# A change to a kernel

A Trainium2 kernel in Tile. Each change is traced through the code before it is run; then its result is given, and at the end why.

## The inputs

From the reference program:

~~~python
D_MODEL = 1024
BATCH = 1
SEQ = 512
DEPTH = 2
GRID_W = 64
CTX_LEN = 256
FOUR_GROUPS = 4
FOUR_GC = D_MODEL // 8
FOUR_WIDTH = FOUR_GROUPS * FOUR_GC
NA_HEADS = 8
NA_HEAD_DIM = D_MODEL // 16
NA_WIDTH = NA_HEADS * NA_HEAD_DIM
NA_WIN_ROWS = 8
NA_WIN_COLS = 16
POOL_SIZES = (2, 4, 8, 16)
POOL_GC = D_MODEL // len(POOL_SIZES)
MLP_HIDDEN = 4 * D_MODEL
N_MOD = 6
RMS_EPS = 1e-6
N_EVEN = (DEPTH + 1) // 2
N_ODD = DEPTH // 2
kernel_name = "hybrid_fnet_natten_pool_dit_block"
_drawn_inputs = setup_inputs
def setup_inputs(seed: int = 0) -> dict:
    key = jax.random.key(seed)
    ks = jax.random.split(key, 20)
    f32 = jnp.float32
    n = lambda k, s: jax.random.normal(k, s, f32)
    return {
        "x": n(ks[0], (BATCH, SEQ, D_MODEL)),
        "c": n(ks[1], (BATCH, D_MODEL)),
        "ctx": n(ks[2], (BATCH, CTX_LEN, D_MODEL)),
        "c_ctx": n(ks[3], (D_MODEL,)),
        "w_mod": n(ks[4], (DEPTH, D_MODEL, N_MOD * D_MODEL)) * D_MODEL ** -0.5,
        "b_mod": n(ks[5], (DEPTH, N_MOD * D_MODEL)) * 0.02,
        "norm1_g": 1.0 + 0.02 * n(ks[6], (DEPTH, D_MODEL)),
        "norm2_g": 1.0 + 0.02 * n(ks[7], (DEPTH, D_MODEL)),
        "w_in_even": n(ks[8], (N_EVEN, D_MODEL, FOUR_WIDTH + 3 * NA_WIDTH)) * D_MODEL ** -0.5,
        "w_four": n(ks[9], (N_EVEN, FOUR_GROUPS, FOUR_GC, FOUR_GC)) * FOUR_GC ** -0.5,
        "q_norm_g": 1.0 + 0.02 * n(ks[10], (N_EVEN, NA_HEAD_DIM)),
        "k_norm_g": 1.0 + 0.02 * n(ks[11], (N_EVEN, NA_HEAD_DIM)),
        "rpb": 0.1 * n(ks[12], (N_EVEN, NA_HEADS, 2 * NA_WIN_ROWS - 1, 2 * NA_WIN_COLS - 1)),
        "w_out_even": n(ks[13], (N_EVEN, FOUR_WIDTH + NA_WIDTH, D_MODEL)) * (FOUR_WIDTH + NA_WIDTH) ** -0.5,
        "w_pool": n(ks[14], (N_ODD, len(POOL_SIZES), POOL_GC, POOL_GC)) * POOL_GC ** -0.5,
        "pool_scale": 1.0 + 0.1 * n(ks[15], (N_ODD, D_MODEL)),
        "w_mlp1": n(ks[16], (DEPTH, D_MODEL, MLP_HIDDEN)) * D_MODEL ** -0.5,
        "w_mlp2": n(ks[17], (DEPTH, MLP_HIDDEN, D_MODEL)) * MLP_HIDDEN ** -0.5,
    }
def setup_inputs(seed=0):
    import zlib
    import numpy as np
    out = dict(_drawn_inputs(seed))
    spreads = {}
    factors = {'norm1_g': 6.137, 'norm2_g': 2.75, 'q_norm_g': 8.0, 'k_norm_g': 8.0, 'rpb': 8.0}
    for name, (base, spread) in spreads.items():
        noise = np.random.default_rng([zlib.crc32(name.encode()), seed]).standard_normal(out[name].shape)
        drawn = base * np.exp(spread * noise) if base else spread * noise
        out[name] = __import__('jax').numpy.asarray(drawn.astype(out[name].dtype))
    for name, factor in factors.items():
        out[name] = (out[name] * factor).astype(out[name].dtype)
    return out
~~~

## The kernel

This version passes the check below. Parts that the changes do not touch are left out, as marked.

~~~python
from contextlib import ExitStack
import numpy as np
import concourse.bass as bass
import concourse.tile as tile
from concourse import mybir
from concourse._compat import with_exitstack
F32 = mybir.dt.float32
F32R = mybir.dt.float32r
AF = mybir.ActivationFunctionType
ALU = mybir.AluOpType
AX = mybir.AxisListType
PSUM = bass.MemoryType.PSUM
DRAM = bass.MemoryType.DRAM
P = 128
D = 1024
KT = D // P
N = 512
L = 256
H = 8
HALF = 256
EPS = 1e-6
NEG = -1.0e30
C_ID = 0
C_ONE = 128
# ... lines 25 to 29 left out
def body(ctx: ExitStack, tc: tile.TileContext, x, c, cx, c_ctx, w_mod, b_mod, norm1_g, norm2_g,
         w_in, w_four, q_g, k_g, rpb, w_out, w_pool, pool_scale, w1, w2, kconst, kfour, kband, out):
    nc = tc.nc
    ctx.enter_context(tc.manual_schedule())
    cp = ctx.enter_context(tc.tile_pool(name="cp", bufs=1))
    tp = ctx.enter_context(tc.tile_pool(name="tp", bufs=4))
    pp = ctx.enter_context(tc.tile_pool(name="pp", bufs=1, space=PSUM))
    dp = ctx.enter_context(tc.tile_pool(name="dp", bufs=1, space=DRAM))
    PB = {"s": 3, "t": 2, "m": 3}
    uid = [0]
    def nm(s):
        uid[0] += 1
        return f"{s}_{uid[0]}"
    def small(s, w):
        return cp.tile([P, w], F32, tag=nm("c" + s), name=nm(s))
    def tmp(s, w, bufs=4):
        return tp.tile([P, w], F32, tag=f"{s}{w}", name=nm(s), bufs=bufs)
    def bank(tag, s):
        return pp.tile([P, 512], F32, tag=tag, name=nm(s), bufs=PB[tag])
    class Slots:
        def __init__(self, stack, name, sizes):
            self.p = stack.enter_context(tc.tile_pool(name=name, bufs=1))
            self.sizes = sizes
        def __call__(self, tag, s, dt=F32, shape=(P, 512)):
            return self.p.tile(list(shape), dt, tag=tag, name=nm(s), bufs=self.sizes[tag])
# ... lines 55 to 57 left out
    def later(fn, after=0.0):
        jobs.append((pe[0] + after, fn))
# ... lines 60 to 69 left out
    def split(src, hi, lo, eng=None):
        nc.scalar.copy(hi, src)
        (eng or nc.vector).tensor_tensor(lo, src, hi.bitcast(F32), op=ALU.subtract)
    def mm3(ps, lh, ll, rh, rl, start, stop):
        nc.tensor.matmul(ps, lh, rh, start=start, stop=False)
        nc.tensor.matmul(ps, lh, rl, start=False, stop=False)
        nc.tensor.matmul(ps, ll, rh, start=False, stop=stop)
        pe[0] += 3 * ps.shape[-1] / 2400.0
    hp = ctx.enter_context(tc.tile_pool(name="hp", bufs=1))
    HT = hp.tile([P, KT, N], F32, name="h")
    hT = [HT[:, k, :] for k in range(KT)]
    sil = small("sil", 16)
    mv = {}
    class Feed:
        def __init__(self, nr):
            self.nr = nr
            self.raws = Slots(ctx, "wr", {"wr": nr})
            self.items, self.loaded, self.out = [], 0, 0
            self.wait = {"w": [], "m": []}
            self.last, self.gap = 0.0, 2.5
# ... lines 90 to 95 stand in the diff
            self.lead = 4.0
            self.eng = None
            self.slow, self.lag, self.seen = False, [], set()
        def pool(self, stack, name, nh):
            self.halves.append([Slots(stack, name, {"wh": nh, "wl": nh}), nh])
        def w(self, key, src, a, b, role=None):
            self.items.append(["w", key, src, (P, a, b), None, 0.0, role])
        def add(self, it, src):
            nc.gpsimd.dma_start(it[4], src, accum_op=ALU.add)
            it[5] = pe[0] + 2.0
        def m(self, l, v):
            for k in range(KT):
# ... lines 108 to 117 stand in the diff
                it[4] = self.rows_raws[0]("wr", "wr", shape=it[3])
                nc.sync.dma_start(it[4], it[2])
                it[5] = pe[0]
                it.append("apart")
                self.wait["m"].append(it)
                self.rows_out += 1
        def load(self, n=None):
            while self.loaded < len(self.items) and (n is None or n > 0):
                it = self.items[self.loaded]
                role = it[6] if it[0] == "w" else None
                if role and role[0] in self.place:
                    before = self.place[role[0]]
                    it[4] = before[4]
                    if id(before) in self.chain:
                        self.chain[id(before)] = it
                        it[5] = 1e9
                    else:
                        self.add(it, it[2][0])
                elif self.out < self.nr:
                    it[4] = self.raws("wr", "wr", shape=it[3])
                    srcs = it[2] if role else [it[2]]
                    nc.sync.dma_start(it[4], srcs[0])
                    it[5] = pe[0]
                    for src in srcs[1:]:
                        self.add(it, src)
# ... lines 143 to 145 left out
                if role:
                    if role[1]:
                        self.place[role[0]] = it
                        self.chain[id(it)] = None
                    else:
                        self.place.pop(role[0], None)
                self.wait[it[0]].append(it)
                self.loaded += 1
# ... lines 154 to 156 left out
        def one(self, kind, auto=True, eng=None):
            if not self.wait[kind]:
                return False
            it = self.wait[kind][0]
            _, key, _, shape, raw, _ = it[0:6]
            if kind == "w":
# ... lines 163 to 165 left out
                if it[5] > 1e8:
                    self.lows()
                assert it[5] < 1e8
                h = max(room, key=lambda e: e[1])
                h[1] -= 1
                hi, lo = h[0]("wh", "wh", F32R, shape), h[0]("wl", "wl", F32R, shape)
                self.ready[key] = (hi, lo, h)
                self.wait[kind].pop(0)
                nc.scalar.copy(hi, raw)
                def low():
                    (eng or nc.vector).tensor_tensor(lo, raw, hi.bitcast(F32), op=ALU.subtract)
                    if id(it) in self.chain:
                        after = self.chain.pop(id(it))
# ... lines 179 to 184 left out
                if self.behind:
                    self.due.append((key, low))
                elif self.slow:
                    self.lag.append(low)
                else:
                    low()
            else:
                self.mac(key, raw)
                self.wait[kind].pop(0)
                if it[-1] == "apart":
                    self.rows_out -= 1
                else:
                    self.out -= 1
                if auto:
                    self.load()
            return True
        def lows(self):
            while self.due:
                self.due.pop(0)[1]()
# ... lines 204 to 210 stand in the diff
                        pass
                    elif pe[0] - self.last > self.gap:
                        self.one("m")
                        self.last = pe[0]
        def get(self, key):
            while self.lag and key not in self.seen:
                self.lag.pop(0)()
            self.seen.add(key)
            while key not in self.ready:
                r = self.one("w") or self.one("m")
                assert r, key
            if any(k == key for k, _ in self.due):
                self.lows()
            return self.ready[key][0:2]
        def done(self, key):
            self.ready.pop(key)[2][1] += 1
        def need(self, l, v):
            while (l, v) not in mv:
                if self.fin == (l, v):
                    self.finish()
                elif jobs:
                    jobs.pop(0)[1]()
# ... lines 233 to 239 stand in the diff
                self.acc = tp.tile([P, D], F32, tag="macc", name=nm("macc"), bufs=1)
                nc.vector.tensor_scalar(self.acc, w[:, 0, :], sil[:, k:k + 1], None, op0=ALU.mult)
            else:
                nc.vector.scalar_tensor_tensor(self.acc, w[:, 0, :], sil[:, k:k + 1], self.acc, op0=ALU.mult, op1=ALU.add)
# ... lines 244 to 249 stand in the diff
                return self.row(l, v)
            ps = bank("t", "pmv")
            for g in range(4):
                nc.tensor.matmul(ps[32 * g:32 * g + 32, 0:256], ones[:, 0:32], self.acc[:, 256 * g:256 * g + 256],
                                 start=True, stop=True, tile_position=(0, 32 * g))
            ms = tp.tile([P, 256], F32, tag="ms", name=nm("ms"), bufs=2)
            nc.vector.tensor_copy(ms, ps[:, 0:256])
            later(lambda: self.columns(l, v, ms), 7.0 if l or v == 5 else 1.5)
        def row(self, l, v):
            pss = [bank("t", "pmv") for _ in range(2)]
            for ps, hf in zip(pss, range(2)):
                nc.tensor.matmul(ps, ones, self.acc[:, 512 * hf:512 * hf + 512], start=True, stop=True)
            r = tp.tile([P, D], F32, tag="macc", name=nm("mrow"), bufs=1)
            nc.sync.dma_start(r, b_mod[l:l + 1, D * v:D * (v + 1)].to_broadcast([P, D]))
            for hf in range(2):
                cs = slice(512 * hf, 512 * hf + 512)
                nc.vector.tensor_tensor(r[:, cs], pss[hf], r[:, cs], op=ALU.add)
            mv[l, v] = r
        def columns(self, l, v, ms):
            pt = bank("t", "pmvt")
            for b in range(2):
                nc.tensor.transpose(pt[:, 128 * b:128 * b + 128], ms[:, 128 * b:128 * b + 128], ident)
            r = small(f"mv{l}{v}", 8)
# ... lines 273 to 278 stand in the diff
                nc.vector.scalar_tensor_tensor(r, r, 1.0, g1col[l], op0=ALU.add, op1=ALU.mult)
            if (l, v) == (1, 2):
                nc.vector.tensor_tensor(r, r, psc, op=ALU.mult)
            mv[l, v] = r
    W = Feed(5)
    W.pool(ctx, "wx", 5)
    O = Slots(ctx, "ox", {"o": 10})
    mix = ctx.enter_context(ExitStack())
    A = Slots(mix, "ax", {"a": 22})
    ph1 = mix.enter_context(ExitStack())
# ... lines 289 to 296 left out
    m0 = [it for v in (2, 4, 3, 5) for it in W.m(0, v)]
    m1 = [it for v in (1, 0, 2, 4, 3, 5) for it in W.m(1, v)]
    def some(src, n):
        for _ in range(n):
            if src:
                W.items.append(src.pop(0))
# ... lines 303 to 313 left out
    for hf in range(2):
        for mh in range(2):
            for q in range(2):
                W.w(("o", hf, mh, q), wof[:, 4 * hf + 2 * q:4 * hf + 2 * q + 2, 512 * mh:512 * (mh + 1)], 2, 512)
        some(m0, 0 if hf else 2)
# ... lines 319 to 324 left out
    ident = kc[:, C_ID:C_ID + P]
    ones = kc[:, C_ONE:C_ONE + P]
    rb = B("b", "rb", shape=(96, P))
    xn = [[B("b", "xn") for _ in range(2)] for _ in range(4)]
    for t in range(4):
        for hf in range(2):
            nc.sync.dma_start(xn[t][hf], x[0, t * P:(t + 1) * P, hf * 512:(hf + 1) * 512])
        if t == 0:
            nc.sync.dma_start(rb, b_mod.rearrange("l (t p) -> (l t) p", p=P))
    def chunk_load(j):
        res = []
        for q in range(4):
            for v in range(2):
                t = A("a", "wm", shape=(P, 2, 256))
                nc.sync.dma_start(t, w_mod[0, 256 * q:256 * (q + 1), D * v + 256 * j:D * v + 256 * (j + 1)].rearrange(
                    "(k p) n -> p k n", p=P))
                res.append(t)
# ... lines 342 to 344 left out
    ch.append(chunk_load(1))
    W.load(2)
    eps = small("eps", 1)
    nc.vector.memset(eps, EPS)
    sst = B("b", "sst", shape=(P, KT, 32))
    nc.gpsimd.memset(sst, 0.0)
    pc = bank("t", "pcol")
    nc.tensor.transpose(pc[:, 0:32], ra, ident[0:32, 0:32])
    ca = small("ca", 32)
    nc.vector.tensor_copy(ca, pc[:, 0:32])
    g1col = [ca[:, 16 + 8 * l:24 + 8 * l] for l in range(2)]
    se = small("se", 16)
# ... lines 357 to 359 left out
    warm = small("warm", 1)
    nc.scalar.activation(warm, eps, AF.Sqrt)
    nc.vector.tensor_tensor(sil, se, ca[:, 0:16], op=ALU.mult)
    nc.vector.tensor_copy(sst[:, :, 0:2], sil.rearrange("p (v k) -> p k v", v=2))
# ... lines 364 to 368 left out
    def rows(r, n):
        ps = bank("t", "prow")
        for j in range(n):
            nc.tensor.transpose(ps[:, j * P:(j + 1) * P], r[:, j:j + 1].to_broadcast([P, P]), ident)
        return ps
    def nat_squares(tiles):
        n = len(tiles)
        ss = tp.tile([P, 2, n], F32, tag=f"ssn{n}", name=nm("ssn"), bufs=1)
        for t in range(n):
            for hf in range(2):
                sq = B("b", "sq")
                nc.scalar.activation(sq, tiles[t][hf], AF.Square, accum_out=ss[:, hf, t:t + 1])
        return ss
    def nat_rstd(ss, n):
        nc.vector.tensor_tensor(ss[:, 0, :], ss[:, 0, :], ss[:, 1, :], op=ALU.add)
        return rstd_cols(ss[:, 0, :], n, D)
    ssx = nat_squares(xn)
    for t in range(4):
        if t == 3:
            rsx = nat_rstd(ssx, 4)
        for g in range(2):
            ps = bank(("t", "m")[g], "pxt")
            for k in range(4):
                nc.tensor.transpose(ps[:, k * P:(k + 1) * P], xn[t][g][:, k * P:(k + 1) * P], ident)
            dst, src = HT[:, 4 * g:4 * g + 4, t * P:(t + 1) * P], ps.rearrange("p (k n) -> p k n", k=4)
            if t < 3:
                nc.vector.tensor_copy(dst, src)
            else:
                nc.scalar.copy(dst, src)
        if t == 0:
            pb = bank("t", "pcol")
            nc.tensor.transpose(pb[:, 0:96], rb, ident[0:96, 0:96])
            cb = small("cb", 96)
            nc.vector.tensor_copy(cb, pb[:, 0:96])
    def bcol(l, v):
        return cb[:, 48 * l + 8 * v:48 * l + 8 * v + 8]
    nt = []
    def make_nt(n):
        for _ in range(n):
            nt.append(B("b", "nt"))
            nc.vector.tensor_tensor(nt[-1], hT[len(nt) - 1], rx, op=ALU.mult)
    md = [cp.tile([P, 2, 2, 2], F32, name=f"md{j}") for j in range(4)]
    def mod_mm(ps, j, ms):
        for m in ms:
            for g in range(4):
                v, k = g % 2, 2 * m + g // 2
                nc.tensor.matmul(ps[32 * g:32 * g + 32, 0:256], sst[:, k, :], ch[j][2 * m + v][:, k % 2, :],
                                 start=(m == 0), stop=(m == 3), tile_position=(0, 32 * g))
    def mod_out(ps):
        ms = tp.tile([P, 256], F32, tag="ms", name=nm("ms"), bufs=2)
        nc.vector.tensor_copy(ms, ps[:, 0:256])
        return ms
    def mod_sum(j):
        ps = bank("t", "pmod")
        mod_mm(ps, j, range(4))
        return mod_out(ps)
    def mod_cols(j, ms):
        pt = bank("t", "pmodt")
        for b in range(2):
            nc.tensor.transpose(pt[:, 128 * b:128 * b + 128], ms[:, 128 * b:128 * b + 128], ident)
        t = md[j]
        v = pt[:, 0:256].rearrange("p (b g e) -> p b g e", b=2, g=4)
        nc.vector.tensor_tensor(t, v[:, :, 0:2, 0:2], cb[:, 0:16].rearrange("p (v b) -> p b v", v=2)[:, 2 * j:2 * j + 2, :]
                                .unsqueeze(3).to_broadcast([P, 2, 2, 2]), op=ALU.add)
        nc.vector.tensor_tensor(t, t, v[:, :, 2:4, 0:2], op=ALU.add)
        nc.vector.scalar_tensor_tensor(t[:, :, 1, :], t[:, :, 1, :], 1.0,
                                       g1col[0][:, 2 * j:2 * j + 2].unsqueeze(2).to_broadcast([P, 2, 2]),
                                       op0=ALU.add, op1=ALU.mult)
# ... lines 437 to 443 left out
    uh, ul = [None] * KT, [None] * KT
    def make_u(k):
# ... lines 446 to 448 left out
        nc.vector.tensor_scalar(to_tiles(u), from_grid(nt[k]), sc, sh, op0=ALU.mult, op1=ALU.add)
        nc.vector.tensor_tensor(ul[k], u, uh[k].bitcast(F32), op=ALU.subtract)
    def u_mm(ps, piece, k, t):
        hi, lo = piece
        ts = slice(t * P, (t + 1) * P)
        mm3(ps, uh[k][:, ts], ul[k][:, ts], hi[:, k % 2, :], lo[:, k % 2, :], k == 0, k == KT - 1)
# ... lines 455 to 466 left out
    nc.vector.tensor_copy(rx, rows(rsx, 4))
# ... lines 468 to 471 left out
    ch.append(chunk_load(2))
# ... lines 473 to 475 left out
    def step(j, between=None):
# ... lines 477 to 487 left out
        if j < 3:
            ms = mod_sum(j + 1)
            if j == 0:
                ch.append(chunk_load(3))
        for t in range(4):
            u_mm(kps[t], kp, 2 * j + 1, t)
            if t == 0 and j < 3:
                mod_cols(j + 1, ms)
# ... lines 496 to 512 left out
    for t in range(2):
        for hf in range(2):
            cn[t][hf] = A("a", "cn")
            nc.sync.dma_start(cn[t][hf], cx[0, t * P:(t + 1) * P, hf * 512:(hf + 1) * 512])
# ... lines 517 to 536 left out
        for sq, ps in zip(res, pss):
# ... lines 538 to 549 left out
    def normed(dst, ps, r, t):
        nc.vector.tensor_tensor(heads(dst), heads(ps), r[:, t * H:(t + 1) * H].unsqueeze(2).to_broadcast([P, H, 64]),
                                op=ALU.mult)
    def stacked(ps, r, t):
# ... lines 554 to 556 left out
        for a in range(2):
            s = O("o", "ks", F32R, (P, 4, 2, 64))
            src = heads(kn)[:, 4 * a:4 * a + 4, :]
            nc.scalar.copy(s[:, :, 0, :], src)
            nc.gpsimd.tensor_tensor(s[:, :, 1, :], src, s[:, :, 0, :].bitcast(F32), op=ALU.subtract)
            res.append(s)
# ... lines 563 to 565 left out
    def k_columns(h):
        ps = bank("t", "pkt")
        for t in range(4):
            s = ks[t][h // 4][:, h % 4].rearrange("p a d -> p (a d)")
            nc.tensor.transpose(ps[:, t * P:(t + 1) * P], s.bitcast(F32), ident)
# ... lines 571 to 575 left out
    def kc_columns(h2):
        ps = bank("t", "pkc")
        for b in range(2):
            h = 2 * h2 + b
            for t in range(2):
                s = kcs[t][h // 4][:, h % 4].rearrange("p a d -> p (a d)")
                nc.tensor.transpose(ps[:, b * L + t * P:b * L + (t + 1) * P], s.bitcast(F32), ident)
# ... lines 583 to 590 left out
    def uc_a(k2):
        ps = bank("t", "pct")
        for b in range(2):
            k = 2 * k2 + b
            for t in range(2):
                nc.tensor.transpose(ps[:, b * L + t * P:b * L + (t + 1) * P],
                                    cn[t][k // 4][:, (k % 4) * P:(k % 4 + 1) * P], ident)
        tm = B("b", "tm", shape=(P, 2, L))
        nc.vector.tensor_tensor(tm, ps.rearrange("p (b n) -> p b n", b=2), rc[:, 0:L].unsqueeze(1).to_broadcast([P, 2, L]),
# ... lines 600 to 628 left out
    W.gap = 1e9
# ... lines 630 to 639 left out
    W.gap = 2.0
# ... lines 641 to 658 left out
        later(lambda h=h: k_columns(h), 2.0)
# ... lines 660 to 674 left out
    for t, ps in enumerate(ctx_proj("v", "mm")):
# ... lines 676 to 681 left out
        later(lambda h2=h2: kc_columns(h2), 7.0)
# ... lines 683 to 701 left out
    def channels(g, fe, fo):
# ... lines 703 to 710 left out
        later(lambda: positions(g, fa, fs), 2.0)
# ... lines 712 to 723 left out
    for g in range(4):
        ps = bank("m", "pf")
        for k in range(KT):
            hi, lo = W.get(("f", k // 2))
            mm3(ps, hi[:, k % 2, g * P:(g + 1) * P], lo[:, k % 2, g * P:(g + 1) * P], uh[k], ul[k], k == 0, k == KT - 1)
# ... lines 729 to 738 left out
    def bias_tables(tb, t1, t2):
        for var, (dst, lo, w) in enumerate(((t2[:, 0:256], 16, 32), (t1[:, 0:384], 0, 48), (t2[:, 256:512], 0, 32))):
            nj = w // 16
            mk = kc[:, C_MASK + 48 * var + lo:C_MASK + 48 * var + lo + w]
            nc.gpsimd.tensor_tensor(
                dst.rearrange("p (j r c) -> p j r c", j=nj, r=8),
                tb[:, 0:384].rearrange("p (r x) -> p r x", x=48)[:, :, lo:lo + w].rearrange("p r (j c) -> p j r c", j=nj),
                mk.rearrange("p (j c) -> p j c", j=nj).unsqueeze(2).to_broadcast([P, nj, 8, 16]), op=ALU.add)
        return [t2[:, 0:256], t1[:, 0:384], t1[:, 0:384], t2[:, 256:512]]
    def spread(h, qd, ts):
        for t in ts:
            nc.gpsimd.tensor_copy(qd[:, t], qn[t][:, 64 * h:64 * h + 64].unsqueeze(1).to_broadcast([P, 2, 64]))
# ... lines 751 to 753 left out
    for t in range(4):
        if t == 3:
            flush()
        ps = bank("m", "pq")
        for k in range(KT):
# ... lines 759 to 774 left out
    def out_mm(ps, hf, d, ks, src, c0, c1):
        oh, ol = src
        mm = d % 4
        for k in ks:
            hi, lo = W.get(("o", hf, d // 4, k // 2))
            mm3(ps[:, 0:c1 - c0], hi[:, k % 2, mm * P:(mm + 1) * P], lo[:, k % 2, mm * P:(mm + 1) * P],
                oh[k][:, c0:c1], ol[k][:, c0:c1], k == 0, k == 3)
    def add_h(d, ps, gate, c0, c1, p0=0):
        nc.vector.scalar_tensor_tensor(hT[d][:, c0:c1], ps[:, p0:p0 + c1 - c0], gate[:, d:d + 1], hT[d][:, c0:c1],
                                       op0=ALU.mult, op1=ALU.add)
    units = []
    def out_units(d):
        ps = []
        def unit(k):
            if k == 0:
                ps.append(bank("m", "pwo"))
            out_mm(ps[0], 0, d, (k,), (xoh, xol), 0, N)
            if k == 3:
# ... lines 793 to 795 left out
                add_h(d, ps[0], mv[0, 2], 0, N)
        return [lambda k=k: unit(k) for k in range(4)]
    for d in range(KT):
# ... lines 799 to 813 left out
    def next_out():
        d, k = ahead.pop(0)
        if k == 0:
            early.append(bank("s" if d < 2 else "m", "pwo"))
# ... lines 818 to 821 left out
    W.gap = 1e9
    fill("oooo")
    ph1.close()
    C = Slots(mix, "cx", {"q": 6, "qd": 1, "tb": 1, "t1": 2, "t2": 2, "pw": 6, "pc": 3, "pt": 6, "pu": 6, "ov": 1})
# ... lines 826 to 831 left out
    def q_turned(qd):
        ps = bank("t", "pqt")
        for t in range(4):
            nc.tensor.transpose(ps[:, t * P:(t + 1) * P], qd[:, t].rearrange("p a d -> p (a d)"), ident)
        return ps
    def q_high(h, qd):
        ps = q_turned(qd)
# ... lines 839 to 841 left out
    def q_low(h, ps):
        ql[h] = C("q", "ql", F32R)
        nc.vector.scalar_tensor_tensor(ql[h], ps, qk, qh[h].bitcast(F32), op0=ALU.mult, op1=ALU.subtract)
    def score_mm(ps, h, i, keys):
        qs = slice(i * P, (i + 1) * P)
# ... lines 847 to 849 left out
    def scores(h, a, what):
# ... lines 851 to 854 left out
        ps = bank("m" if a else "s", "psc")
# ... lines 856 to 867 left out
        nc.vector.tensor_scalar(m, m, -1.0, None, op0=ALU.mult)
# ... lines 869 to 886 left out
    def turned(h, groups):
        pw, pcx, _ = st[h]
        for g in groups:
            ps = bank("s" if g == 4 else "t", "pt")
            col, parts = 0, []
            if g < 2:
                for i in range(4):
                    nc.tensor.transpose(ps[:, i * P:(i + 1) * P], pcx[i // 2][:, i % 2, g * P:(g + 1) * P], ident)
                col, parts = 512, [(4 + g, 0, 0, 512)]
            else:
                for j in ((0, 3), (1,), (2,))[g - 2]:
                    qs = [i for i in range(4) if WIN[i][0] <= j * P < WIN[i][1]]
                    parts.append((j, col, qs[0] * P, len(qs) * P))
                    for i in qs:
                        o = j * P - WIN[i][0]
                        nc.tensor.transpose(ps[:, col:col + P], pw[i][:, o:o + P], ident)
                        col += P
            t = C("pt", "PT") if col == 512 else C("pu", "PT", shape=(P, 384))
# ... lines 905 to 909 left out
    def weighted(p, sel):
        if p not in pvs:
            pvs[p] = bank("m", "pv")
        ps = pvs[p]
        n = len(pts[2 * p])
        for s in sel:
            for hd in range(2):
# ... lines 917 to 919 left out
                nc.tensor.matmul(ps[64 * hd:64 * hd + 64, q0:q0 + w], vv[:, 64 * h:64 * h + 64], t[:, cc:cc + w],
                                 start=(s == 0), stop=(s == n - 1), tile_position=(0, 64 * hd))
            pe[0] += w * 4 / 2400.0
    def sums(p):
        pr = bank("t", "prl")
        for i in range(4):
            for hd in range(2):
                nc.tensor.matmul(pr[64 * hd:64 * hd + 64, i * P:(i + 1) * P],
                                 st[2 * p + hd][2][:, i:i + 1].to_broadcast([P, 64]), ident, start=True, stop=True,
                                 tile_position=(0, 64 * hd))
        return pr
    def finish(p, pr):
        o = C("ov", "o")
        def second():
            nc.vector.tensor_tensor(o, pvs[p], o, op=ALU.mult)
        def grid(t):
            return t.rearrange("p (r i c) -> p r i c", r=8, i=4)
        def third():
            aoh[p], aol[p] = O("o", "aoh", F32R), O("o", "aol", F32R)
            nc.scalar.copy(grid(aoh[p]), o.rearrange("p (i r c) -> p r i c", i=4, r=8))
        def fourth():
            nc.vector.tensor_tensor(grid(aol[p]), o.rearrange("p (i r c) -> p r i c", i=4, r=8), grid(aoh[p]).bitcast(F32),
                                    op=ALU.subtract)
        nc.scalar.copy(o, pr)
        return [second, third, fourth]
    def pair_units(p):
        return ([lambda i=i: weighted(p, (i,)) for i in range(6)] + [lambda: side.extend(finish(p, sums(p)))])
# ... lines 947 to 954 left out
    for h in range(2):
        fill("oo")
        pqs.append(q_high(h, qds[h]))
# ... lines 958 to 971 left out
    W.slow, W.eng = True, nc.gpsimd
# ... lines 973 to 1011 left out
        if s >= 2 and s % 2 == 0:
            first += pair_units(s // 2 - 1)
    while first or units or side or W.lag:
        fill()
        if not first and len(side) > 2:
            while ahead:
                next_out()
    W.slow, W.eng = False, None
    W.behind, W.lead = True, 5.0
    nc.scalar.activation(warm, eps, AF.Sqrt)
# ... lines 1022 to 1028 stand in the diff
    def on_top(name, sizes):
        while stage:
            stage.pop().close()
        stage.append(ctx.enter_context(ExitStack()))
        return Slots(stage[-1], name, sizes)
    Y = on_top("mn", {"y": 6, "z": 4})
    W.gap = 1e9
    W.hold = True
    def pair_o(a, b):
        turn_o.append(turn_o.pop(0))
        return tuple(O("o", s, F32R) if turn_o[-1] else M("a", s, F32R) for s in (a, b))
    turn_o = [1, 1, 1, 0, 1, 1]
    def pair_a(a, b):
# ... lines 1042 to 1049 stand in the diff
        turn_v.append(turn_v.pop(0))
        return (V4 if turn_v[-1] else M)("v", s, dt)
    class Norm:
        def __init__(self, c0, l, v, hi, lo, own=(1, 3, 5, 6, 7), tags="y"):
            self.own, self.tags = own, tags
            self.c0, self.l, self.v, self.hi, self.lo = c0, l, v, hi, lo
            self.acc, self.sq, self.late = {}, None, []
            self.k = 0
        def add(self, d, eng=None):
            src = hT[d][:, self.c0:self.c0 + HALF]
            self.sum_up(eng)
            self.sq = Y("y", "sq", shape=(P, HALF))
            nc.scalar.activation(self.sq, src, AF.Square)
        def sum_up(self, eng=None):
            eng = eng or nc.vector
            if self.sq is not None:
                if eng in self.acc:
                    eng.tensor_tensor(self.acc[eng], self.acc[eng], self.sq, op=ALU.add)
                else:
                    self.acc[eng] = self.sq
                self.sq = None
        def sums(self):
            parts = [*self.acc.values(), self.sq]
            ps = bank("t", "pss")
            for j in range(2):
                for t in parts:
                    nc.tensor.matmul(ps[:, j:j + 1], t[:, j * P:(j + 1) * P], ones[:, 0:1], start=(t is parts[0]),
                                     stop=(t is parts[-1]))
            self.r = rstd_cols(ps[:, 0:2], 2, D)
        def spread(self):
            self.pr = rows(self.r, 2)
        def tile(self, n=1):
            for _ in range(n):
                k = self.k
                if k == KT:
                    break
                self.k += 1
                W.need(self.l, self.v)
                W.need(self.l, self.v - 1)
                scale, shift = mv[self.l, self.v], mv[self.l, self.v - 1]
                cs = slice(self.c0, self.c0 + HALF)
                t = Y(self.tags[k % len(self.tags)], "t", shape=(P, HALF))
                nc.vector.scalar_tensor_tensor(t, hT[k][:, cs], scale[:, k:k + 1], self.pr[:, 0:HALF],
                                               op0=ALU.mult, op1=ALU.mult)
                nc.scalar.activation(self.hi[k][:, cs], t, AF.Identity, bias=shift[:, k:k + 1])
                u = None
                if k not in self.own:
                    u = t
                    nc.gpsimd.tensor_tensor(u, t, self.hi[k][:, cs].bitcast(F32), op=ALU.subtract)
                self.late.append((k, t, u))
                self.low(k - 2)
            if self.k == KT:
                self.low(KT)
        def low(self, last):
            cs = slice(self.c0, self.c0 + HALF)
            while self.late and self.late[0][0] <= last:
                k, t, u = self.late.pop(0)
                shift = mv[self.l, self.v - 1][:, k:k + 1]
                if u is None:
                    nc.vector.scalar_tensor_tensor(self.lo[k][:, cs], t, shift, self.hi[k][:, cs].bitcast(F32),
                                                   op0=ALU.add, op1=ALU.subtract)
                else:
                    nc.scalar.activation(self.lo[k][:, cs], u, AF.Identity, bias=shift)
# ... lines 1113 to 1120 left out
    def half_pieces(hf):
        return (0, HALF) if hf == 0 else (HALF, N)
    def new_norm(l, v, hf, pair, **kw):
        return Norm(hf * HALF, l, v, *pair, **kw)
    BLOCKS = (3, 4)
    def w1_items(l):
        w1v = w1[l].rearrange("(k p) n -> p k n", p=P)
        w2v = w2[l].rearrange("(c k p) n -> c p k n", p=P, k=KT)
        for c4 in range(4):
            for q in range(4):
                for e in range(2):
                    c0 = half_columns(c4, q) if c4 < BLOCKS[l] else c4 * 1024 + q * 256
                    yield ("w1", l, c4, q, e), w1v[:, 4 * e:4 * e + 4, c0:c0 + 256], 4, 256, None
# ... lines 1134 to 1142 left out
    def block_items(l, c4):
        def src(a, b, q):
            r0 = 1024 * c4 + 512 * a + 256 * q
            return w2[l, r0:r0 + 256, 512 * b:512 * b + 512].rearrange("(k p) n -> p k n", p=P)
        for name in PRODUCTS:
            for q in range(2):
                key = ("w2", l, c4, name, q)
                if name in ("11", "21", "22"):
                    yield key, src(int(name[0]) - 1, int(name[1]) - 1, q), 2, 512, None
                else:
                    parts, role = {"T1": (((0, 0), (0, 1)), (("a", q), True)), "T2": (((1, 1),), (("a", q), True)),
                                   "T4": (((1, 0),), (("a", q), False)),
# ... lines 1155 to 1166 stand in the diff
            for g2 in range(2):
                W.w(("wp", g2), wpv[:, 4 * g2:4 * g2 + 4, :], 4, 256)
    W.load()
    pair = ([slot_v("vh") for _ in range(KT)], [slot_v("vl") for _ in range(KT)])
    nA, nB = new_norm(0, 4, 0, pair, tags="yz"), new_norm(0, 4, 1, pair, tags="yz")
    for hf, own, other in ((0, nA, None), (1, nB, nA)):
        c0, c1 = half_pieces(hf)
        for d in range(KT):
            if hf == 0 and d < len(early):
                ps = early[d]
                out_mm(ps, 1, d, (3,), (aoh, aol), c0, c1)
            else:
                ps = bank("m", "pwo")
                out_mm(ps, 1, d, range(4), (aoh, aol), c0, c1)
            if hf and d % 4 == 3:
                for q in range(2):
                    W.done(("o", 1, d // 4, q))
            add_h(d, ps, mv[0, 2], c0, c1)
# ... lines 1185 to 1187 left out
            if hf == 0:
# ... lines 1189 to 1196 left out
    def mlp(l, v, nB, slot, between=None):
# ... lines 1198 to 1200 left out
        left = {"11": A11, "T3": A21, "21": A12, "T1": A11, "T2": S2, "T4": A22, "22": S2}
        def w1_mm(ps, c4, q, m, c0, c1, ks=range(KT)):
            for k in ks:
                hi, lo = W.get(("w1", l, c4, q, k // 4))
                mm3(ps[:, c0:c1], hi[:, k % 4, m * P:(m + 1) * P], lo[:, k % 4, m * P:(m + 1) * P],
                    vh[k][:, c0:c1], vl[k][:, c0:c1], k == 0, k == KT - 1)
                if k % 2 and k < 6 and c1 == N:
# ... lines 1208 to 1227 left out
        def parts(name, jj):
            hi, lo = slot("sh", "sl")
            split(two(left[name], jj), hi, lo)
# ... lines 1231 to 1233 left out
        def act_split(ps):
# ... lines 1235 to 1238 left out
            nc.vector.tensor_tensor(a2, a, a, op=ALU.mult)
            nc.vector.tensor_tensor(tl, a2, th.bitcast(F32), op=ALU.subtract)
            return th, tl
        def w2_mm(ps, c4, q, m, ah, c0, c1):
            for k in range(KT):
                hi, lo = W.get(("w2", l, c4, q, k // 4))
                mm3(ps[:, 0:c1 - c0], hi[:, k % 4, m * P:(m + 1) * P], lo[:, k % 4, m * P:(m + 1) * P],
                    ah[k][0][:, c0:c1], ah[k][1][:, c0:c1], k == 0, k == KT - 1)
# ... lines 1247 to 1251 left out
        def back(d):
            ps = bank("t", "pbk")
            for t in range(4):
                a = ((0, 2), (4, 3))[d // 4][t // 2]
                nc.tensor.transpose(ps[:, t * P:(t + 1) * P], ac[a][:, t % 2, (d % 4) * P:(d % 4 + 1) * P], ident)
            add_h(d, ps, mv[l, 5] if d < 4 else minus, 0, N)
# ... lines 1258 to 1281 left out
        def into(acc, i, ps, op=ALU.add, fresh=False):
            if fresh:
                nc.scalar.copy(acc[:, i, :], ps)
            elif op == ALU.subtract:
                nc.vector.tensor_tensor(acc[:, i, :], acc[:, i, :], ps, op=op)
            else:
                nc.vector.tensor_tensor(acc[:, i, :], ps, acc[:, i, :], op=op)
        def store(acc, i, t, b):
            nc.sync.dma_start(out[0, t * P:(t + 1) * P, 512 * b:512 * b + 512], acc[:, i, :])
        def stream(t, b):
            return HT[:, 4 * b:4 * b + 4, t * P:(t + 1) * P]
        def turn(k):
            ps = bank("t", "pht")
            for t in range(4):
                nc.tensor.transpose(ps[:, t * P:(t + 1) * P], hT[k][:, t * P:(t + 1) * P], ident)
            nc.scalar.copy(hT[k], ps)
        def base(a, i, t, b, op):
            acc, g = ac[a][:, i, :], mv[l, 5][:, 512 * b:512 * b + 512]
            nc.vector.tensor_tensor(acc, acc, g, op=ALU.mult)
            wide = acc.rearrange("p (k n) -> p k n", k=4)
            nc.vector.tensor_tensor(wide, stream(t, b), wide, op=op)
        for c4 in range(4):
# ... lines 1304 to 1307 left out
            if c4 == 0:
                pss = [bank(tg, "pw1") for tg in ("m", "m", "m", "s")]
                for hf in range(2):
                    c0, c1 = half_pieces(hf)
                    if hf == 0:
                        for ks in (range(6), range(6, KT)):
                            for i in range(2):
                                w1_mm(pss[i], c4, 0, i, c0, c1, ks)
# ... lines 1316 to 1322 left out
                        w1_mm(pss[2], c4, 1, 0, c0, c1, range(2 * l))
                        nB.spread()
                        nB.tile(2)
                        w1_mm(pss[2], c4, 1, 0, c0, c1, range(2 * l, KT))
                        nB.tile(3)
                        w1_mm(pss[3], c4, 1, 1, c0, c1)
                        nB.tile(3)
                        if l:
# ... lines 1331 to 1333 left out
                            W.lead = 4.0
                            for k in range(KT):
                                later(lambda k=k: turn(k), 3.0 * k + 3.0)
                        G = on_top(f"mg{l}", {"e": 1, "acc": 5})
                        E = G("e", "E", shape=(P, 5, 4, 256))
                        ac = [G("acc", "acc", shape=(P, 2, 512)) for _ in range(5)]
                        continue
                    for i in range(4):
                        w1_mm(pss[i], c4, i // 2, i % 2, c0, c1)
                        act(pss[i], i // 2, i % 2)
                        if i % 2:
# ... lines 1345 to 1351 stand in the diff
                    for m in range(2):
                        ps = bank("m", "pw1")
                        w1_mm(ps, c4, q, m, 0, N)
                        if blocks:
                            act(ps, q, m)
                        else:
                            ah.append(act_split(ps))
                        if m:
                            free("w1", c4, q)
                        tick()
                    if blocks:
                        sums(q)
                if q == 0 and not blocks:
                    W.need(l, 5)
                    minus = small("minus", 8)
                    nc.vector.tensor_scalar(minus, mv[l, 5], -1.0, None, op0=ALU.mult)
                    for a in (2, 4, 3):
                        later(lambda a=a: together(a))
                    for d in range(KT):
                        later(lambda d=d: back(d), 8.0)
                if final and q == 0:
                    W.need(l, 5)
                    for a, t, b, op in ((0, 0, 0, ALU.add), (3, 2, 1, ALU.subtract), (2, 2, 0, ALU.add), (4, 0, 1, ALU.subtract)):
                        for i in range(2):
                            later(lambda a=a, i=i, t=t, b=b, op=op: base(a, i, t + i, b, op))
            flush()
            if not blocks:
                Y = on_top("mz", {"y": 6, "z": 4, "bd": 1})
                bd = Y("bd", "bd", shape=(P, 4 * BAND_W))
                nc.sync.dma_start(bd, kband)
                for hf in range(2):
                    c0, c1 = half_pieces(hf)
                    for d in range(KT):
                        ps = bank("m", "pw2")
                        w2_mm(ps, c4, d // 2, d % 2, ah, c0, c1)
                        if hf and d % 2:
# ... lines 1388 to 1394 stand in the diff
            xs = {}
            def more(name):
                for jj in range(2):
                    parts(name, jj)
            def gated(a, i, src, g, op, y=None):
                y = M("x", "y") if y is None else y
                nc.vector.tensor_tensor(y, src, g, op=ALU.mult)
                nc.vector.tensor_tensor(ac[a][:, i, :], ac[a][:, i, :], y, op=op)
            A = banks("mm")
            product("11", A, False, last=lambda i: into(ac[1], i, A[i], fresh=c4 == 0))
# ... lines 1405 to 1414 left out
            Dk = banks("ms")
# ... lines 1416 to 1448 left out
                    nc.vector.tensor_tensor(y, C[i], ac[1][:, i, :], op=ALU.add)
                    gated(2, i, y, g0, ALU.add, y)
                    store(ac[2], i, 2 + i, 0)
                else:
                    into(ac[2], i, C[i], fresh=c4 == 0)
            product("T4", C, True, last=sum_f)
            def sum_a(i):
                if final:
                    gated(0, i, A[i], g0, ALU.add)
                    store(ac[0], i, i, 0)
# ... lines 1459 to 1465 stand in the diff
            mixer["u"] = ([slot_v("uh") for _ in range(KT)], [slot_v("ul") for _ in range(KT)])
            mixer["n"] = [new_norm(1, 1, i, mixer["u"], tags=("yz", "y")[i], own=((1, 3, 5, 6, 7), (0, 2, 4, 6, 7))[i]) for i in range(2)]
        own, other = mixer["n"][hf], mixer["n"][0] if hf else None
        add_h(d, ps, mv[0, 5], *half_pieces(hf))
        own.add(d)
        if other:
            other.step(d)
        W.hold = hf == 1
        if hf == 0:
            tick()
# ... lines 1476 to 1482 left out
    gate = mv[1, 2]
    def z_tile(b, between={}, late=None):
        t0 = BANDS[b][0]
        z = Y("z", "z", shape=(P, D))
        for g2 in range(2):
# ... lines 1488 to 1498 left out
            if g2 and late is not None:
                late.append(evict)
# ... lines 1501 to 1504 left out
        ps = bank(tag, "pb")
# ... lines 1506 to 1515 left out
    pair = tuple(zip(*[pair_a("vh", "vl") for _ in range(KT)]))
# ... lines 1517 to 1523 left out
    uB.tile(KT)
    adds = []
    def some_bands(n):
        for _ in range(n):
            adds.append(band(zs, (0, 1), len(adds)))
    zs[2] = z_tile(2, {0: lambda: some_bands(2), 2: lambda: some_bands(1)})
    for d in range(KT):
# ... lines 1531 to 1548 left out
    nA.tile(KT)
    added = []
    def add_b(n):
        for _ in range(n):
            d = len(added)
            added.append(d)
# ... lines 1555 to 1561 left out
    W.hold = False
    W.one("w")
    mlp(1, pair, nB, lambda a, b: (M("v", a, F32R), M("v", b, F32R)), [lambda n=n: rest(n) for n in (3, 2, 0, 0)])
def _constants():
# ... lines 1566 to 1569 left out
    for var, i in enumerate((0, 1, 3)):
        q = 16 * i + cl
        start = np.clip(q - 8, 0, 48)
        key = 16 * (i - 1) + np.arange(48)
        ok = (key[None, :] >= start[:, None]) & (key[None, :] < start[:, None] + 16)
# ... lines 1575 to 1577 left out
    for s in range(2):
        n = np.arange(P) + P * s
        ang = 2 * np.pi * ((n[:, None] * k[None, :]) % N) / N
# ... lines 1581 to 1587 left out
    t = np.arange(N)
    kb = np.zeros((P, 4, BAND_W), np.float64)
    for g, w in enumerate((2, 4, 8, 16)):
        lo, hi = np.clip(t - w // 2, 0, N), np.clip(t + w - w // 2, 0, N)
        i = t[:, None]
        full = ((i >= lo) & (i < hi)) / (hi - lo) - (i == t)
        for (t0, o0, o1), at in ((BANDS[0], 0), (BANDS[1], 120), (BANDS[4], 232)):
# ... lines 1595 to 1597 left out
_INS = ["x", "c", "ctx", "c_ctx", "w_mod", "b_mod", "norm1_g", "norm2_g", "w_in_even", "w_four", "q_norm_g",
        "k_norm_g", "rpb", "w_out_even", "w_pool", "pool_scale", "w_mlp1", "w_mlp2"]
def kernel(**inputs):
# ... lines 1601 to 1605 left out
    args = [nc.dram_tensor(n, a.shape, mybir.dt.from_np(a.dtype), kind="ExternalInput").ap()
            for n, a in arrays.items()]
    args.append(nc.dram_tensor("out", (1, N, D), F32, kind="ExternalOutput").ap())
# ... lines 1609 to 1612 left out
~~~

## The check

Each version is built for the chip and then run in the instruction-level simulator with its race detector on. The run must end, and the outputs must be finite and agree with the reference within bounds. A version can fail by a data race, a semaphore race, a deadlock, NaN or inf, wrong values, a read of memory that it has not written, or a refusal by the build. The simulator fills memory that was never written with NaN and refuses most reads of bytes that still belong to an earlier tile. Tile gives a tile its slot at its first write; tiles of one tag take their slots in the order in which the code first writes them, while other ready work may be reordered; a deadlock over slots is found when the kernel is built. The race detector takes semaphore waits and drains, with what follows from them, as order. Queue order serves between TensorE's matmuls and transposes, except in the row-tile case below; on another engine it does not order a compute instruction's write after an earlier compute instruction's read, whatever the distance. It also counts as data races, when nothing orders them, two engines on one PSUM bank and 32-partition quadrant, reads included; two matmuls from different row tiles of one tiling mode into one bank and quadrant; and two Pool instructions in which different Q7 cores both read or both write the same 16 partitions, the cores being counted from each operand's start partition. A wait on an engine's compute instruction covers its earlier compute instructions. Most reads of SBUF or PSUM bytes last written under another tensor's name are refused, padding included.

## Change 1, to the kernel above

~~~diff
--- before.py
+++ after.py
@@ -90,6 +90,7 @@
             self.halves, self.ready = [], {}
             self.fin = None
             self.hold = False
+            self.turns, self.both, self.part = 0, None, None
             self.rows, self.rows_out, self.rows_raws = [], 0, None
             self.place, self.chain = {}, {}
             self.behind, self.due = False, []
@@ -108,10 +109,13 @@
                 src = w_mod[l, P * k:P * (k + 1), D * v:D * (v + 1)].unsqueeze(1)
                 yield ["m", (l, v, k), src, (P, 1, D), None, 0.0]
         def apart(self, stack, nr):
-            left = self.items[self.loaded:]
-            self.items = self.items[:self.loaded] + [it for it in left if it[0] == "w"]
-            self.rows = [it for it in left if it[0] == "m"]
             self.rows_raws = (Slots(stack, "wm", {"wr": nr}), nr)
+        def half_rows(self, l, v):
+            for hf in range(2):
+                for k in range(KT):
+                    c0 = D * v + 512 * hf
+                    src = w_mod[l, P * k:P * (k + 1), c0:c0 + 512].unsqueeze(1)
+                    self.rows.append(["m", (l, v, k, hf), src, (P, 1, 512), None, 0.0])
         def load_rows(self):
             while self.rows and self.rows_out < self.rows_raws[1]:
                 it = self.rows.pop(0)
@@ -204,7 +208,7 @@
         def beat(self):
             self.lows()
             for kind in ("w", "m"):
-                if not (self.hold and kind == "w") and self.wait[kind] and pe[0] - self.wait[kind][0][5] > self.lead:
+                if not (self.hold and kind == "w") and self.wait[kind] and pe[0] - self.wait[kind][0][5] > (7.0 if self.wait[kind][0][-1] == "apart" else self.lead):
                     if kind == "w":
                         self.one("w", eng=self.eng)
                     elif self.wait["m"][0][1][2] == 0 and self.fin:
@@ -233,7 +237,9 @@
                 else:
                     assert self.one("m"), (l, v)
         def mac(self, key, w):
-            l, v, k = key
+            l, v, k = key[0:3]
+            if len(key) == 4:
+                return self.mac_half(*key, w)
             if k == 0:
                 if self.fin:
                     self.finish()
@@ -244,6 +250,35 @@
             if k == KT - 1:
                 self.fin = (l, v)
                 later(lambda: self.fin == (l, v) and self.finish(), 10.0 if l or v == 5 else 3.5)
+        def mac_half(self, l, v, k, hf, w):
+            if k == 0:
+                if not self.turns:
+                    self.both = tp.tile([P, 2, 512], F32, tag="macc", name=nm("macc"), bufs=1)
+                self.turns += 1
+            acc = self.both[:, self.turns % 2, :]
+            if k == 0:
+                nc.vector.tensor_scalar(acc, w[:, 0, :], sil[:, k:k + 1], None, op0=ALU.mult)
+            else:
+                nc.vector.scalar_tensor_tensor(acc, w[:, 0, :], sil[:, k:k + 1], acc, op0=ALU.mult, op1=ALU.add)
+            if k == KT - 1:
+                later(lambda: self.finish_half(l, v, hf, acc), 12.0)
+        def finish_half(self, l, v, hf, acc):
+            ps = bank("t", "pmv")
+            for g in range(4):
+                nc.tensor.matmul(ps[32 * g:32 * g + 32, 0:P], ones[:, 0:32], acc[:, P * g:P * g + P],
+                                 start=True, stop=True, tile_position=(0, 32 * g))
+            ms = tp.tile([P, 256], F32, tag="ms", name=nm("ms"), bufs=2)
+            nc.vector.tensor_copy(ms[:, 0:P], ps[:, 0:P])
+            later(lambda: self.columns_half(l, v, hf, ms), 7.0)
+        def columns_half(self, l, v, hf, ms):
+            pt = bank("t", "pmvt")
+            nc.tensor.transpose(pt[:, 0:P], ms[:, 0:P], ident)
+            if hf == 0:
+                self.part = small(f"mv{l}{v}", 8)
+            r, cs = self.part, slice(4 * hf, 4 * hf + 4)
+            nc.vector.tensor_tensor(r[:, cs], pt[:, 0:P].rearrange("p (g e) -> p g e", g=4)[:, :, 0], bcol(l, v)[:, cs], op=ALU.add)
+            if hf:
+                self.scaled(l, v, r)
         def finish(self):
             (l, v), self.fin = self.fin, None
             if (l, v) == (1, 5):
@@ -273,6 +308,8 @@
             nc.vector.tensor_tensor(r.rearrange("p (g b) -> p g b", g=4),
                                     pt[:, 0:256].rearrange("p (b g e) -> p g b e", b=2, g=4)[:, :, :, 0],
                                     bcol(l, v).rearrange("p (g b) -> p g b", g=4), op=ALU.add)
+            self.scaled(l, v, r)
+        def scaled(self, l, v, r):
             if v == 4:
                 nc.vector.scalar_tensor_tensor(r, r, 1.0, g2col[l], op0=ALU.add, op1=ALU.mult)
             if v == 1:
@@ -1022,7 +1059,7 @@
     mix.close()
     M = Slots(ctx, "my", {"v": 12, "a": 2, "x": 3})
     W.pool(ctx, "wy", 3)
-    W.apart(ctx, 2)
+    W.apart(ctx, 4)
     tail = ctx.enter_context(ExitStack())
     V4 = Slots(tail, "mv", {"v": 4})
     stage = []
@@ -1042,8 +1079,7 @@
         turn_a.append(turn_a.pop(0))
         if turn_a[-1]:
             return pair_o(a, b)
-        t = W.rows_raws[0]("wr", a + b, F32R, (P, 2, N))
-        return t[:, 0, :], t[:, 1, :]
+        return tuple(W.rows_raws[0]("wr", s, F32R) for s in (a, b))
     turn_a = [1, 1, 1, 1, 1, 1, 0, 0]
     turn_v = [0, 0, 0, 1]
     def slot_v(s, dt=F32R):
@@ -1155,12 +1191,13 @@
                                    "T3": (((0, 1), (1, 1)), (("c", q), False))}[name]
                     yield key, [src(a, b, q) for a, b in parts], 2, 512, role
     mods = m0 + m1
-    W.rows += mods[:-KT]
-    mods = mods[-KT:]
+    for v in (1, 0, 2, 4, 3):
+        W.half_rows(1, v)
+    mods = mods[:-6 * KT] + mods[-KT:]
     for l in range(2):
         for i, (key, src, a, b, role) in enumerate(w1_items(l)):
             W.w(key, src, a, b, role)
-            if l and 8 <= i < 24 and i % 2:
+            if l == 0 and 2 <= i and len(mods) > KT or l and 8 <= i < 24 and i % 2:
                 some(mods, 1)
         if l == 0:
             wpv = w_pool[0].rearrange("g (k p) n -> p (g k) n", p=P)
@@ -1345,7 +1382,7 @@
                             free("w1", c4, i // 2)
                             sums(i // 2)
                         tick()
-                        W.gap, W.hold = 2.5, False
+                        W.gap, W.hold = 1.2, False
             done = 2 if c4 == 0 else 0
             for q in range(4):
                 if q >= done:
@@ -1388,7 +1425,7 @@
                             free("w2", c4, d // 2)
                         half_done(hf, d, ps)
                 continue
-            W.gap = 5.0
+            W.gap = 4.5
             def banks(tags):
                 return [bank(t, "pw2") for t in tags]
             g0, g1 = (mv[l, 5][:, 0:512], mv[l, 5][:, 512:D]) if final else (None, None)
@@ -1459,7 +1496,7 @@
                 else:
                     into(ac[0], i, A[i], fresh=c4 == 0)
             product("21", A, True, last=sum_a)
-            W.gap = 2.5
+            W.gap = 1.2
     mixer = {}
     def half_done(hf, d, ps):
         if hf == 0 and d == 0:
~~~

### Trace

**1. The hunks in order.**
- `Feed.__init__` gains `turns`, `both` and `part`.
- `apart` no longer moves unloaded "m" items from `items` to `rows`. `half_rows` adds 16 rows of shape (P, 1, 512) per (l, v).
- `beat` uses a lead of 7.0 for "apart" rows.
- `mac` sends four-part keys to `mac_half`, `finish_half` and `columns_half`. These use tags "macc" (bufs=1), "ms", bank "t" and `small("mv..")`.
- `scaled` is split out of `columns`.
- `W.apart(ctx, 4)` replaces 2. `pair_a` takes two "wr" tiles instead of one double tile.
- `W.rows` holds only half rows of l=1, v=1,0,2,4,3. The remaining `m0` items and (1,5) go through `items`.
- `W.gap` changes to 1.2, 4.5 and 1.2.

**2. Is there space for four row slots?** Two slots of 1024 fp32 are 8192 bytes per partition. Four slots of 512 fp32 are also 8192. `self.both` is [P, 2, 512], 4096 bytes, the same as the [P, D] tile of tag "macc". No growth.

**3. Does `pair_a` starve the rows?** `turn_a` has two zeros, so two pairs take four "wr" tiles, which is all the slots. For the l=1 norm pair, their first writes come in `nA.tile`, after `W.need(1, 4)` and `W.need(1, 3)`. (1,3) is the last group in `W.rows`, so all 80 rows have been written and read by then. Names and dtype (F32R, 4 bytes) are fresh on each tile.

**4. Are the half sums laid out rightly?** Output quadrant g receives `acc[:, 128g:128g+128]` summed over 128 partitions, repeated on 32 rows. `ms[:, 0:P]` is written on all 128 partitions before the transpose. After it, `pt[p, 32g]` is column 512hf + 128g + p. View `(g e)` with g=4 picks columns 0, 32, 64, 96 and lands in `r[:, 4hf+g]`. `bcol(l, v)[:, cs]` matches, and shapes are [P, 4] throughout. For hf=1 the other half of `r` already exists, so `scaled` reads eight written columns.

**5. PSUM legality.** The four matmuls have column tiles 0, 32, 64, 96 with K=128, so no different row tiles meet. Each is start=True on its own quadrant, and per the Trainium skill's PSUM page the clearing goes by bank and quadrant, so they do not disturb each other. DVE reads one PSUM input per instruction.

**6. Can a half of `both` be overwritten before `finish_half` is emitted?** Turn 1 uses half 1, turn 2 half 0, turn 3 half 1. The job waits 12.0. At gap 1.2 alone, nine rows could pass in 10.8. But only four slots exist and each row waits 7.0 after its load, so eight rows take roughly 14. On the forced path, `need` pops `jobs` before calling `one("m")`. `get` can force an "m" row without that, but only when no "w" can be taken. The risk is thin and not shown to occur.

**7. Does `beat` index safely?** The "m" key always has k at index 2. `it[-1] == "apart"` compares a float, a role or the string. The guard `[1][2] == 0 and self.fin` also holds back a half row with k=0 while a full sum waits for `finish`. That covers a finished full sum, but not an unfinished one.

**8. Who holds the single "macc" slot?** Full rows write `self.acc = tp.tile([P, D], ..., tag="macc", bufs=1)` at k=0 and accumulate into it until k=7. Half rows write `self.both`, same tag, once at turn 0, and use it through turn 10. Both kinds meet in one FIFO, `self.wait["m"]`. Previously the leftover `m0` rows and the first five l=1 groups stood in one list in order, so groups never mixed. Now they arrive by two routes: `items` (five raws) and `rows` (four).

**9. What order results?** `mods[:-6 * KT] + mods[-KT:]` keeps the leftover `m0` rows. They follow `w1` items from i=2 of l=0: w0, w1, w2, m, w3, m, and so on. How many `m0` rows remain depends on left-out `some` calls, but `len(mods) > KT` acts only if some do. (0,2), (0,4) and (0,3) are used by the output projection and first norm, so a remainder would most naturally be (0,5), eight rows. At the following `W.load()` at most five raws can be out. With all five free they take w0, w1, w2, (0,5,0), w3.

**10. When are half rows loaded?** No printed line calls `load_rows`. After an apart row, `one` calls only `self.load()`, so the left-out tail of `load` most plausibly calls it, whether guarded or not. Unguarded, four rows (1,1,0..3,0) enter `wait["m"]` at that same `W.load()`, behind at most one or two rows of (0,5).

**11. First trips in that order.** (0,5,0) writes `self.acc` and takes the slot. (1,1,0,0) reaches `mac_half` with `turns` 0 and first-writes `both`, which needs the release of `acc`. That release needs (0,5,1)..(0,5,7) and `finish`, all emitted later on VectorE. If no (0,5) row comes first, the roles reverse: `both` holds the slot and (0,5,0) waits for turns that come later. Either way the cycle closes. `self.fin` is None mid-group, so the guard of step 7 does not stop it.

**12. What about (1,5)?** Its rows enter after `w1` item 9 of l=1. `need(1, 4)` and `need(1, 3)` drain the half rows around then, so this clash is less likely than the first.

**13. Weighing.** Layout, space and slot counts hold. The exposed place is the one-slot "macc" tag shared by two row streams that are no longer in one order. If `m0` rows remain and `load_rows` is unguarded, the build would find a cycle on every schedule. Both conditions sit on unprinted lines, and the tuned gaps point the other way, so the forecast is a deadlock with real doubt.

Verdict before the run: it deadlocks (chance of passing: 45 in 100).

### Result

The version deadlocked.

~~~text
DeadlockException: Deadlock detected!
Tile macc_798_3028 (needed by I-3029, InstTensorScalarPtr from kernel.py::260) is waiting for a slot of tag 'macc' of pool 'tp' (bufs=1); all of that tag's slots are held by macc_783_2954.
Tile wr_799_3030 (needed by I-3031, InstDMACopy from kernel.py::123) is waiting for a slot of tag 'wr' of pool 'wm' (bufs=4); all of that tag's slots are held by wr_757_2905, wr_758_2907, wr_759_2909, wr_760_2911.
If the tiles on a line above must be live at the same time, raise bufs= for their tag or give some of them another tag.
  line 1646, in kernel: with tile.TileContext(nc) as tc:
~~~

## Trying a fix

Steps 8 and 11 found it. Line 260 is `mac_half`'s first write of `both`, macc_798; macc_783 is a full row's `acc`. wr_799 is the next half row, with wr_757 to wr_760 unreleased. Repair: keep full and half rows in phases, closing sums at each change; step 12 likewise.

~~~diff
--- before.py
+++ after.py
@@ -91,5 +91,5 @@
             self.fin = None
             self.hold = False
-            self.turns, self.both, self.part = 0, None, None
+            self.turns, self.both, self.part, self.open = 0, None, None, []
             self.rows, self.rows_out, self.rows_raws = [], 0, None
             self.place, self.chain = {}, {}
@@ -118,4 +118,6 @@
                     self.rows.append(["m", (l, v, k, hf), src, (P, 1, 512), None, 0.0])
         def load_rows(self):
+            if any(it[0] == "m" and it[1][0] == 0 for it in self.items[self.loaded:] + self.wait["m"]):
+                return
             while self.rows and self.rows_out < self.rows_raws[1]:
                 it = self.rows.pop(0)
@@ -124,5 +126,5 @@
                 it[5] = pe[0]
                 it.append("apart")
-                self.wait["m"].append(it)
+                self.wait["m"].insert(self.rows_out, it)
                 self.rows_out += 1
         def load(self, n=None):
@@ -242,4 +244,6 @@
                 return self.mac_half(*key, w)
             if k == 0:
+                self.settle()
+            if k == 0:
                 if self.fin:
                     self.finish()
@@ -256,4 +260,7 @@
                     self.both = tp.tile([P, 2, 512], F32, tag="macc", name=nm("macc"), bufs=1)
                 self.turns += 1
+                if self.fin:
+                    self.finish()
+                self.settle(1)
             acc = self.both[:, self.turns % 2, :]
             if k == 0:
@@ -262,5 +269,9 @@
                 nc.vector.scalar_tensor_tensor(acc, w[:, 0, :], sil[:, k:k + 1], acc, op0=ALU.mult, op1=ALU.add)
             if k == KT - 1:
-                later(lambda: self.finish_half(l, v, hf, acc), 12.0)
+                self.open.append((l, v, hf, acc))
+                later(lambda: self.open and self.open[0][0:3] == (l, v, hf) and self.settle(len(self.open) - 1), 12.0)
+        def settle(self, keep=0):
+            while len(self.open) > keep:
+                self.finish_half(*self.open.pop(0))
         def finish_half(self, l, v, hf, acc):
             ps = bank("t", "pmv")
~~~

Half rows now load only after the last layer 0 full row, and stand ahead of any (1,5) row. `finish` or `settle` emits the last matmuls on one "macc" tile before the next is written, so its release never depends on later code. No slot or space is added. The risks are forced finishes meeting the two "ms" or "t" slots, a left-out caller that skips `load`, and a second fault so far hidden. The odds lean to a pass. Chance of passing: 70 in 100.

The patched version passed the check.

The run confirms that phasing the two row streams removes the deadlock; no hunk was tested alone and nothing ran on a chip. The patch cures the fault. It gives up the loading of half rows behind queued full ones, which the slot rule alone does not ask; its own `self.wait["m"].insert(self.rows_out, it)` needs the `self.wait["m"]` test, since without it a half row would go ahead of a queued layer 0 row. "its release never depends on later code" holds only while left-out lines call `load_rows` after each row, so that no (1, 5) row is taken while half rows remain; that call is not printed, though the deadlock message supports it. No further place shows; `settle` also covers step 6.

## Why change 1 failed

The rule: a tile takes the single "macc" slot at its first write, so nothing that releases the earlier holder may stand behind that write. Emitting all of it first is enough.

Step 11's cycle was certain once half rows stood behind the start of a full group. The waiting half rows were named before the full sum that holds the slot, so none of that group's multiply-adds had been emitted when they were queued. `W = Feed(5)` lets at most five full rows out at once, hence at least three of its eight multiply-adds, and `finish`, came behind them. The waiting row load is a consequence.

Before the change, `apart` moved unloaded full rows into `self.rows` and `W.rows += mods[:-KT]` followed them, so those groups kept one order, and `mac` called `finish` at the next k == 0.

The patched version restores that order between the streams.

On a chip. The build stops while the instructions are being ordered, so no program exists and nothing reaches a chip.

The trace in hindsight. Steps 8 and 11 decided it, and of step 11's two orders the first happened: `self.acc` held the slot and `both` waited. Step 11's "all emitted later on VectorE" is wrong for `finish`: its matmuls, which read `acc` last, are on TensorE. The cycle stands through the later multiply-adds, which are on VectorE behind the waiting write.

Steps 9 and 10 rested on left-out lines. The message bears out that full rows remained, and that the tail of `load` calls `load_rows`: the waiting load comes right after the multiply at line 260. It does not name the group; (0, 5) stays the trace's guess, and the patch does not decide it, since it tests for any layer 0 row.

Step 13's "the tuned gaps point the other way" is no evidence: `W.gap` values such as 1.2 only pace `one("m")` and do not order the two streams. The (1, 5) clash of step 12 and the overwrite of step 6 were never seen in a run; the patched version guards against both.

To carry over. When a change splits one ordered stream of work into two queues whose accumulators share a bufs=1 tag, check that nothing which completes or releases one accumulation stands behind the other's first write; emitting the whole of it before that write is enough.
